# A change to a kernel

A Trainium2 kernel in Tile. Each change is traced through the code before it is run; then its result is given, and at the end why.

## The inputs

From the reference program:

~~~python
D_MODEL = 1024
BATCH = 1
SEQ = 256
DEPTH = 1
HEAD_DIM = 64
N_MOBA_HEADS = 6
N_DIFF_HEADS = 6
N_SB_HEADS = 6
DIFF_QK_DIM = HEAD_DIM // 2
MOBA_BLOCK = 256
MOBA_TOPK = 3
MOBA_Q_CHUNK = 64
Q_BLOCK = 128
D_FF = 2816
N_BRANCH = 3
LN_EPS = 1e-5
SUBLN_EPS = 1e-5
MOBA_W = N_MOBA_HEADS * HEAD_DIM
DIFF_QK_W = N_DIFF_HEADS * 2 * DIFF_QK_DIM
DIFF_V_W = N_DIFF_HEADS * HEAD_DIM
SB_W = N_SB_HEADS * HEAD_DIM
IN_SIZES = (MOBA_W, MOBA_W, MOBA_W, DIFF_QK_W, DIFF_QK_W, DIFF_V_W, SB_W, SB_W, SB_W, N_BRANCH * D_MODEL)
N_IN = 3 * MOBA_W + 2 * DIFF_QK_W + DIFF_V_W + 3 * SB_W + N_BRANCH * D_MODEL
F32 = jnp.float32
DEPTH_2 = 2
N_A_LAYERS = DEPTH_2 // 2
N_B_LAYERS = DEPTH_2 - N_A_LAYERS
CONV_WIDTH = 3
N_HEADS = 16
HEAD_DIM_2 = D_MODEL // N_HEADS
N_KV_GROUPS = 4
HEADS_PER_GROUP = N_HEADS // N_KV_GROUPS
CMP_BLOCK = 32
CMP_STRIDE = 16
CMP_HIDDEN = 4 * HEAD_DIM_2
SEL_BLOCK = 64
N_SELECT = 16
WINDOW = 512
N_KV_SLOTS = 6
QUERY_CHUNK = 32
EPS = 1e-6
def setup_inputs(seed=0):
    out = dict(first_inputs(seed))
    for name, value in second_inputs(seed + 1).items():
        if name != "x":
            out[name + "_2"] = value
    return out
def setup_inputs(seed=0):
    import zlib
    import numpy as np
    out = dict(_drawn_inputs(seed))
    spreads = {}
    factors = {'b_gate': 8.0,
     'diff_lambda': 3.325,
     'diff_subln_g': 8.0,
     'ffn_norm_2': 3.505,
     'kv_norm_2': 8.0,
     'cmp_pos_2': 2.876,
     'cmp_b1_2': 41.066,
     'k_norm_2': 8.0,
     'q_norm_2': 8.0}
    for name, (base, spread) in spreads.items():
        noise = np.random.default_rng([zlib.crc32(name.encode()), seed]).standard_normal(out[name].shape)
        drawn = base * np.exp(spread * noise) if base else spread * noise
        out[name] = __import__('jax').numpy.asarray(drawn.astype(out[name].dtype))
    for name, factor in factors.items():
        out[name] = (out[name] * factor).astype(out[name].dtype)
    return out
~~~

## The kernel

This version passes the check below. Parts that the changes do not touch are left out, as marked.

~~~python
import math
from contextlib import ExitStack
from itertools import chain, cycle
import concourse.bass as bass
import concourse.tile as tile
from concourse import mybir
from concourse.masks import make_identity
from concourse._compat import with_exitstack
F32 = mybir.dt.float32
F32R = mybir.dt.float32r
BF16 = mybir.dt.bfloat16
AF = mybir.ActivationFunctionType
OP = mybir.AluOpType
AX = mybir.AxisListType
P = 128
NT = 2
D = 1024
KD = D // P
DFF = 2816
FC = DFF // P
HD = 64
NEG = -1e30
UNIT = 1024
ALPHA = 2.0 ** 0.25
LN_EPS = 1e-5
SUBLN_EPS = 1e-5
RMS_EPS = 1e-6
LAMBDA_INIT = 0.8 - 0.6 * math.exp(-0.3 * 0)
# ... lines 29 to 34 stand in the diff
    x, ln_g, ln_b, ffn_w_gate, ffn_w_up, ffn_w_down, w_in, b_gate, diff_lambda, diff_subln_g,
    w_br_moba, w_br_diff, w_br_sb, w_out, ffn_norm_2, ffn_w_gate_up_2, ffn_w_down_2, mix_norm_2,
    conv_w_in_2, conv_w_2, conv_w_out_2, kv_norm_2, kv_w_2, cmp_pos_2, cmp_w1_2, cmp_b1_2,
    cmp_w2_2, k_norm_2, nsa_w_qg_2, q_norm_2, nsa_w_o_2, out,
):
# ... lines 40 to 43 left out
    main = ctx.enter_context(tc.tile_pool(name="main", bufs=1))
    turns = {"acc": cycle(("b0", "b1")), "tp": cycle(("b2", "b3"))}
    def bank(tag, name):
        return psum.tile([P, 512], F32, tag=tag, name=name, bufs=2)
    def acc(name="acc"):
        return bank(next(turns["acc"]), name)
    def tpb(name="tp"):
        return bank(next(turns["tp"]), name)
    def unit(src, nk, n, pool=None, bufs=6, tag=""):
# ... lines 53 to 55 left out
        hi = pool.tile([P, UNIT], F32R, tag=f"whi{tag}", name="whi", bufs=bufs)
        lo = pool.tile([P, UNIT], F32R, tag=f"wlo{tag}", name="wlo", bufs=bufs)
# ... lines 58 to 64 left out
    def units(src, n0, n, per, **kw):
        nk = src.shape[0] // P
        for k0 in range(0, nk, per):
            c = min(per, nk - k0)
            hi, lo = unit(src[k0 * P:(k0 + c) * P, n0:n0 + n], c, n, **kw)
            for j in range(c):
                yield k0 + j, hi[:, j, :], lo[:, j, :]
    def mm3(ps, s, m, start, stop, **kw):
# ... lines 73 to 99 stand in the diff
            xs = (xt[0][:, k, :], xt[1][:, k, :])
# ... lines 101 to 144 stand in the diff
        return g
# ... lines 146 to 152 stand in the diff
        mv = small(2, "mv")
        nc.vector.bn_aggr(mv, st)
        ve = small(1)
        nc.vector.tensor_scalar(ve, mv[:, 1:2], LN_EPS, None, op0=OP.add)
        rs = small(1)
        rsqrt(rs, ve, 1)
        xn = main.tile([P, D], F32, tag="xn", name="xn", bufs=2)
        for i in range(2):
            c = slice(512 * i, 512 * i + 512)
# ... lines 162 to 170 stand in the diff
        for i in range(2):
            c = slice(512 * i, 512 * i + 512)
            nc.scalar.activation(xn[:, c], h[:, t, c], AF.Square, accum_out=ss[:, i:i + 1])
# ... lines 174 to 177 left out
        rs = small(1)
# ... lines 179 to 193 left out
    def ffn(xt, wg, wu, wd, done, nd=6, tail=6, hook=None, ws=None):
        with tc.tile_pool(name="ffn", bufs=1) as fp:
            hid = {}
            ps = {}
            def hidden(f0):
                hh = [fp.tile([P, 2, 256], F32R, tag=f"hh{i}", name=f"hh{i}", bufs=4) for i in range(2)]
                for j in range(2):
                    hid[f0 + j] = [x[:, j:j + 1, :] for x in hh]
# ... lines 202 to 207 stand in the diff
                def gate(t, g):
                    sg[t] = row("sg")
                    nc.scalar.activation(sg[t], g, AF.Silu)
# ... lines 211 to 242 stand in the diff
                            c = slice(m * P, m * P + P)
# ... lines 244 to 253 stand in the diff
                nc.scalar.activation(hh[0], hb, AF.Copy)
                nc.vector.tensor_tensor(hh[1], hb, hh[0].bitcast(F32), op=OP.subtract)
            late = []
            def down(f0, n):
                for f in range(f0, f0 + n):
                    hi, lo = unit(wd[f * P:f * P + P, :], 1, D, fp, nd, "d")
# ... lines 260 to 266 left out
            for f0 in range(4, FC, 2):
# ... lines 268 to 272 left out
                if hook is not None:
                    hook(f0)
            down(*prev)
            for t in range(NT):
                for f, hi, lo in late:
# ... lines 278 to 292 stand in the diff
        def load(f0):
            if f0 == 12:
                gains.update({k: gain(ap) for k, ap in aps.items()})
# ... lines 296 to 299 left out
    ffn(xt, ffn_w_gate[0, 0], ffn_w_up[0, 0], ffn_w_down[0, 0], end0, ws=chain(head, ws),
        hook=later(g=ln_g[0, 0], b=ln_b[0, 0]))
    xt2 = new_xt()
    with tc.tile_pool(name="mix", bufs=1) as mp:
        win = w_in[0]
# ... lines 305 to 335 left out
        nc.vector.reduce_sum(lame, lamp, axis=AX.X)
        nc.scalar.activation(lame, lame, AF.Exp)
        nlam = mp.tile([P, 1], F32, name="nlam")
# ... lines 339 to 342 left out
        nc.vector.tensor_scalar(subg, subg, 1.0 - LAMBDA_INIT, None, op0=OP.mult)
        masks = mp.tile([P, 6], F32, name="masks")
        nc.vector.memset(masks, 0.0)
        for j in range(2):
# ... lines 347 to 359 stand in the diff
            def qdone(m, ps):
                s = qsc[:, 3 * i + m:3 * i + m + 1] if i < 2 else HD ** -0.5
                nc.vector.tensor_scalar(q[:, m, :], ps, s, None, op0=OP.mult)
            def kdone(m, ps):
                for j in range(per):
                    mk = masks[:, 2 + j:3 + j] if per == 4 else masks[:, j:j + 1]
                    if j % 2 == 0:
# ... lines 367 to 375 stand in the diff
            nc.tensor.matmul(ps[:, 128:384], lhsT=qh[:, 128:256], rhs=kh[:, 0:256], start=True, stop=True)
            s = mp.tile([P, 384], F32, tag="s", name="s", bufs=3)
            nm = mp.tile([P, 2], F32, tag="nm", name="nm", bufs=4)
            for t, c in ((0, slice(0, 128)), (1, slice(128, 384))):
                nc.vector.tensor_tensor_reduce(out=s[:, c], in0=ne[:, c], in1=ps[:, c], scale=-slope, scalar=3e38,
                                               op0=OP.add, op1=OP.min, accum_out=nm[:, t:t + 1])
# ... lines 382 to 393 stand in the diff
        def new_ops():
            return tpb("ops")[:, 0:390].rearrange("p (t j d) -> p t j d", t=NT, j=3)
# ... lines 396 to 438 stand in the diff
                nc.vector.tensor_scalar(ss, ss, 1.0 / HD, SUBLN_EPS, op0=OP.mult, op1=OP.add)
                rs = mp.tile([P, 6], F32, tag="ss6", name="ss6", bufs=4)
# ... lines 441 to 454 stand in the diff
                    qh, kh = q[:, hh // 2, :], k[:, hh, :]
                    ps = tpb("z")
                    nc.tensor.matmul(ps[:, 0:256], lhsT=kh[:, 0:128], rhs=qh, start=True, stop=False,
                                     skip_group_check=True)
                    nc.tensor.matmul(ps[:, 256:384], lhsT=kh[:, 128:256], rhs=qh[:, 128:256], start=False,
                                     stop=False, skip_group_check=True)
                    for c in (0, 256):
                        nc.tensor.matmul(ps[:, c:c + P], lhsT=identb, rhs=mstrictb, start=False, stop=True,
                                         skip_group_check=True)
                    nc.vector.tensor_copy(z[:, j, :], ps[:, :384])
                    nc.scalar.activation(e[:, j, :], ps[:, :384], AF.Abs)
# ... lines 466 to 473 stand in the diff
                    nc.tensor.matmul(ps[:, 256:384], lhsT=negu, rhs=e[:, j, 256:384], start=False, stop=True,
                                     skip_group_check=True)
                    nc.tensor.matmul(ps[:, 128:256], lhsT=negones, rhs=e[:, j, 256:384], start=False, stop=True,
# ... lines 477 to 482 stand in the diff
                        nc.tensor.matmul(ops[:, t, j, :], lhsT=z[:, j, c * P:c * P + P], rhs=v[:, kt, b + j, 0:64],
# ... lines 484 to 494 stand in the diff
                nc.sync.dma_start(bg, bcast_rows(b_gate[0, i, hf * 512:hf * 512 + 512], 512))
                def gdone(t, ps):
                    g = mp.tile([P, 512], F32, tag="gt", name="gt", bufs=4)
                    nc.vector.tensor_add(g, ps, bg)
# ... lines 499 to 506 stand in the diff
                for hf in range(2):
                    c = slice(hf * 512, hf * 512 + 512)
                    if i == 0:
                        nc.vector.tensor_mul(merged[t][:, c], ps[hf], gt[t, hf])
                    else:
                        nc.vector.tensor_mul(gt[t, hf], ps[hf], gt[t, hf])
# ... lines 513 to 541 stand in the diff
    def gate_up(l, i):
        w = ffn_w_gate_up_2[l, i]
        return w[:, 0:DFF], w[:, DFF:2 * DFF], ffn_w_down_2[l, i]
    xt = new_xt()
# ... lines 546 to 550 left out
    with tc.tile_pool(name="conv", bufs=1) as cp:
# ... lines 552 to 594 left out
    xt1 = new_xt()
# ... lines 596 to 600 left out
    xt_kv = new_xt()
# ... lines 602 to 608 left out
    kvp = kv_stack.enter_context(tc.tile_pool(name="kv", bufs=1))
    kraw = kvp.tile([P, 4, 528], F32, name="kraw")
    vs = kvp.tile([P, 2, NT, 4, 65], F32, name="vs")
    nc.gpsimd.memset(vs[:, :, :, :, 64:65], 1.0)
    knb = kvp.tile([P, 3, HD], F32, name="knb")
# ... lines 614 to 620 stand in the diff
                    nc.scalar.activation(kvraw[:, t], p4, AF.Copy)
                    return
                kr = kt.tile([P, 4, HD], F32, tag="kr", name="kr", bufs=2)
                nc.vector.tensor_copy(kr, p4[:, 0])
                nc.scalar.activation(vs[:, b - 1, t, :, 0:64], p4[:, 1], AF.Copy)
                sq = kt.tile([P, 4, HD], F32, tag="sqk", name="sqk", bufs=2)
                nc.scalar.activation(sq, kr, AF.Square)
                ss = kt.tile([P, 4], F32, tag="ssk", name="ssk", bufs=4)
                nc.vector.reduce_sum(ss, sq, axis=AX.X)
                nc.vector.tensor_scalar(ss, ss, 1.0 / HD, RMS_EPS, op0=OP.mult, op1=OP.add)
# ... lines 631 to 646 stand in the diff
    posr = kvp.tile([32, P], F32, name="posr")
    nc.sync.dma_start(posr, cmp_pos_2.rearrange("s (j e) d -> (s j) (e d)", e=2))
# ... lines 649 to 655 stand in the diff
        return main.tile([P, D], F32, tag="xn", name=name, bufs=2)
    def compress_in():
        posp = acc()
        nc.tensor.transpose(posp[:, 0:32], posr, ident[0:32, 0:32])
        nc.vector.tensor_copy(pos.rearrange("p a b -> p (a b)"), posp[:, 0:32])
        for s in range(2):
# ... lines 662 to 675 left out
            for g in range(4):
                for j0 in (0, 8):
                    ag = a[:, g, 2 * j0:2 * j0 + 240].rearrange("p (n j e) -> p j n e", j=8, e=2)
                    nc.vector.tensor_tensor(f[:, j0:j0 + 8, g, 0:15], ag[:, :, :, 0],
                                            pos[:, s, j0:j0 + 8, None].to_broadcast([P, 8, 15]), op=OP.add)
# ... lines 681 to 724 stand in the diff
        rms_apply(t, *rms_stat(t), gains["n"], xt_n)
    ffn(xt_f, *gate_up(1, 0), end6, nd=3, tail=3, hook=compress)
    with tc.tile_pool(name="nsa", bufs=1) as ap:
# ... lines 728 to 748 left out
        def queries(bi):
# ... lines 750 to 763 left out
            def turn(t):
                qd = qds[t]
                for j0 in (0, 4):
                    tp = tpb().rearrange("p (k n) -> p k n", k=4)
                    for j in range(4):
                        nc.tensor.transpose(tp[:, j, :], qd[:, j0 + j].rearrange("p a b -> p (a b)"), ident)
                    o = qs[bi][:, j0:j0 + 4, t * P:t * P + P]
# ... lines 771 to 778 stand in the diff
                        k == KD - 1)
                    if k == KD - 1:
# ... lines 781 to 800 left out
        nc.scalar.activation(gtm, gps, AF.Tanh, scale=0.5)
        gc = ap.tile([P, NT, 16, 3], F32, name="gc")
        tp = tpb()
        for t in range(NT):
            nc.tensor.transpose(tp[:, t * 48:t * 48 + 48], gtm[:, t * P:t * P + P], ident[0:48, 0:48])
        nc.vector.tensor_scalar(gc.rearrange("p t h b -> p (t h b)"), tp[:, 0:96], 0.5, 0.5, op0=OP.mult, op1=OP.add)
        vcb = ap.tile([P, 2, 8, HD], F32, name="vcb")
        for hf in range(2):
# ... lines 809 to 815 stand in the diff
                                 blk[:, :, None].to_broadcast([P, 8, HD]))
        go(more[1], 8)
        go(more[0], 9)
        on = [main.tile([P, D], F32, tag="gain", name="on", bufs=3) for _ in range(NT)]
        turns.update(acc=cycle(("b0",)), tp=cycle(("b2",)))
        pc = [ap.tile([P, NT, 8, 16], F32, name=f"pc{hf}") for hf in range(2)]
        state = {}
        def score(hh):
            hf, hq, g = hh // 8, hh % 8, hh // 4
# ... lines 825 to 838 left out
                nm = ap.tile([P, 2], F32, tag="nm", name="nm", bufs=6)
# ... lines 840 to 848 left out
        def turn(hh):
            for b, s in enumerate(state[hh]):
                tp = tpb()
                for j in range(3):
                    nc.tensor.transpose(tp[:, j * P:j * P + P], s[:, j * P:j * P + P], ident)
                pt = ap.tile([P, 384], F32, tag="pt", name="pt", bufs=4)
                nc.scalar.activation(pt, tp[:, 0:384], AF.Copy)
                state[hh][b] = pt
# ... lines 857 to 863 left out
            rs = ap.tile([P, NT, 2, 1], F32, tag="rs", name="rs", bufs=4)
# ... lines 865 to 873 left out
        def compressed(hf):
# ... lines 875 to 894 left out
            for t in range(NT):
# ... lines 896 to 898 left out
                c = slice(hf * 512, hf * 512 + 512)
                nc.vector.tensor_add(on[t][:, c], on[t][:, c], ps)
                yield
# ... lines 902 to 907 stand in the diff
            for hf in range(2):
                c = slice(hf * 512, hf * 512 + 512)
                us = list(units(wo[0:512], hf * 512, 512, 2))
# ... lines 911 to 921 left out
        for hh in range(17):
# ... lines 923 to 948 left out
    turns.update(acc=cycle(("b0", "b1")), tp=cycle(("b2", "b3")))
    kv_stack.close()
    xt = new_xt()
# ... lines 952 to 958 stand in the diff
            nc.vector.scalar_tensor_tensor(h[:, t, c], ps[i], 0.5, h[:, t, c], op0=OP.mult, op1=OP.add)
            nc.sync.dma_start(out[0, t * P:t * P + P, c], h[:, t, c])
    ffn(xt, *gate_up(1, 1), end8)
# ... lines 962 to 965 left out
_OUTS = [((1, 256, 1024), 'float32')]
# ... lines 967 to 973 left out
    arrays, args = {}, []
# ... lines 975 to 984 left out
    got = tuple(r.results[0][f"out_{i}_dram"] for i in range(len(_OUTS)))
    return got[0]
~~~

## The check

Each version is built for the chip and then run in the instruction-level simulator with its race detector on. The run must end, and the outputs must be finite and agree with the reference within bounds. A version can fail by a data race, a semaphore race, a deadlock, NaN or inf, wrong values, a read of memory that it has not written, or a refusal by the build. The simulator fills memory that was never written with NaN and refuses most reads of bytes that still belong to an earlier tile. Tile gives a tile its slot at its first write; tiles of one tag take their slots in the order in which the code first writes them, while other ready work may be reordered; a deadlock over slots is found when the kernel is built. The race detector takes semaphore waits and drains, with what follows from them, as order. Queue order serves between TensorE's matmuls and transposes, except in the row-tile case below; on another engine it does not order a compute instruction's write after an earlier compute instruction's read, whatever the distance. It also counts as data races, when nothing orders them, two engines on one PSUM bank and 32-partition quadrant, reads included; two matmuls from different row tiles of one tiling mode into one bank and quadrant; and two Pool instructions in which different Q7 cores both read or both write the same 16 partitions, the cores being counted from each operand's start partition. A wait on an engine's compute instruction covers its earlier compute instructions. Most reads of SBUF or PSUM bytes last written under another tensor's name are refused, padding included.

## Change 1, to the kernel above

~~~diff
--- before.py
+++ after.py
@@ -29,6 +29,24 @@
 SLOPES = [2.0 ** (-8.0 * i / 12.0) for i in range(1, 13)]
 def bcast_rows(ap, n, parts=P):
     return bass.AP(tensor=ap.tensor, offset=ap.offset, ap=[[0, parts], [1, n]])
+class Turned(list):
+    def __init__(self, parts):
+        super().__init__(parts)
+        self.pending = {}
+    def need(self, *tiles):
+        for t in tiles:
+            for turn in self.pending.pop(t, ()):
+                turn()
+def run(steps):
+    for _ in steps:
+        pass
+def weave(steps, others, rate):
+    due = 0.0
+    for _ in steps:
+        due += rate
+        while due >= 1:
+            next(others, None)
+            due -= 1
 @with_exitstack
 def hybrid_blocks(
     ctx: ExitStack, tc: tile.TileContext,
@@ -73,27 +91,34 @@
         nc.tensor.matmul(ps, lhsT=s[0], rhs=m[0], start=start, stop=False, **kw)
         nc.tensor.matmul(ps, lhsT=s[0], rhs=m[1], start=False, stop=False, **kw)
         nc.tensor.matmul(ps, lhsT=s[1], rhs=m[0], start=False, stop=stop, **kw)
-    def project(xt, src, n0, n, done, per=2, t_outer=False, ws=None):
+    def projecting(xt, src, n0, n, done, per=2, t_outer=False, ws=None):
         nk = src.shape[0] // P
         ws = units(src, n0, n, per) if ws is None else ws
         def step(ps, t, k, hi, lo):
             mm3(ps[:, :n], (xt[0][:, k, t * P:t * P + P], xt[1][:, k, t * P:t * P + P]), (hi, lo), k == 0, k == nk - 1)
+            if k == nk - 1:
+                done(t, ps)
+        xt.need(0)
         if t_outer:
             ws = list(ws)
             for t in range(NT):
+                xt.need(t)
                 ps = acc()
                 for w in ws:
                     step(ps, t, *w)
-                done(t, ps)
+                    yield
         else:
             ps = [acc() for _ in range(NT)]
             for w in ws:
                 for t in range(NT):
+                    xt.need(t)
                     step(ps[t], t, *w)
-            for t in range(NT):
-                done(t, ps[t])
-    def project_t(xt, src, n0, nm, done, per=2):
+                    yield
+    def project(*args, **kw):
+        run(projecting(*args, **kw))
+    def projecting_t(xt, src, n0, nm, done, per=2):
         nk = src.shape[0] // P
+        xt.need(0, 1)
         banks = [acc() for _ in range((nm + 1) // 2)]
         ps = [banks[m // 2][:, (m % 2) * 256:(m % 2) * 256 + 256] for m in range(nm)]
         for k, hi, lo in units(src, n0, nm * P, per):
@@ -101,44 +126,62 @@
             for m in range(nm):
                 c = slice(m * P, m * P + P)
                 mm3(ps[m], (hi[:, c], lo[:, c]), xs, k == 0 and m % 2 == 0, k == nk - 1, skip_group_check=True)
-        for m in range(nm):
-            done(m, ps[m])
+                if k == nk - 1:
+                    done(m, ps[m])
+            yield
+    def project_t(*args, **kw):
+        run(projecting_t(*args, **kw))
     def wide_step(ps, t, xs, k, hi, lo, first, last):
         for h in range(2):
             c = slice(h * 512, h * 512 + 512)
             mm3(ps[t, h], (xs[0][:, k, t * P:t * P + P], xs[1][:, k, t * P:t * P + P]), (hi[:, c], lo[:, c]),
                 first, last)
-    def project_wide(xt, src, done, tail=4, bank=None):
+    def projecting_wide(xt, src, done, lead=0, tail=4, bank=None, k0=0):
         nk = src.shape[0] // P
         ps = {(t, h): (bank or tpb)() for t in range(NT) for h in range(2)}
-        late = []
-        for k, hi, lo in units(src, 0, D, 1):
-            if k < nk - tail:
+        ws = units(src, 0, D, 1)
+        held = []
+        xt.need(0)
+        for k, hi, lo in ws:
+            if k < lead or k >= nk - tail:
+                held.append((k, hi, lo))
+            else:
                 for t in range(NT):
-                    wide_step(ps, t, xt, k, hi, lo, k == 0, k == nk - 1)
-            else:
-                late.append((k, hi, lo))
-        for t in range(NT):
-            for k, hi, lo in late:
-                wide_step(ps, t, xt, k, hi, lo, k == 0, k == nk - 1)
-            done(t, (ps[t, 0], ps[t, 1]))
+                    xt.need(t)
+                    wide_step(ps, t, xt, k0 + k, hi, lo, k == 0, k == nk - 1)
+                    yield
+            if held and k in (lead - 1, nk - 1):
+                for t in range(NT):
+                    xt.need(t)
+                    for u in held:
+                        wide_step(ps, t, xt, k0 + u[0], *u[1:], u[0] == 0, u[0] == nk - 1)
+                        yield
+                    if k == nk - 1:
+                        done(t, (ps[t, 0], ps[t, 1]))
+                held = []
+    def project_wide(*args, **kw):
+        run(projecting_wide(*args, **kw))
     ident = const.tile([P, P], F32)
     make_identity(nc, ident)
     mhalf = const.tile([P, 16], F32)
     nc.vector.memset(mhalf, -0.5)
     def rsqrt(o, v, n):
         nc.gpsimd.tensor_tensor(o, v, mhalf[:v.shape[0], :n], op=OP.pow)
-    def to_xt(src, t, xt, nk=KD, k1=0):
-        for k0 in range(0, nk, 4):
-            c = min(4, nk - k0)
-            tp = tpb()[:, :c * P].rearrange("p (k n) -> p k n", k=c)
-            for j in range(c):
-                nc.tensor.transpose(tp[:, j, :], src[:, (k0 + j) * P:(k0 + j + 1) * P], ident)
-            o = [x[:, k1 + k0:k1 + k0 + c, t * P:t * P + P] for x in xt]
-            nc.scalar.activation(o[0], tp, AF.Copy)
-            nc.vector.tensor_tensor(o[1], tp, o[0].bitcast(F32), op=OP.subtract)
+    def to_xt(src, t, xt, nk=KD, k1=0, then=None):
+        def turn():
+            for k0 in range(0, nk, 4):
+                c = min(4, nk - k0)
+                tp = tpb()[:, :c * P].rearrange("p (k n) -> p k n", k=c)
+                for j in range(c):
+                    nc.tensor.transpose(tp[:, j, :], src[:, (k0 + j) * P:(k0 + j + 1) * P], ident)
+                o = [x[:, k1 + k0:k1 + k0 + c, t * P:t * P + P] for x in xt]
+                nc.scalar.activation(o[0], tp, AF.Copy)
+                nc.vector.tensor_tensor(o[1], tp, o[0].bitcast(F32), op=OP.subtract)
+            if then is not None:
+                then()
+        xt.pending.setdefault(t, []).append(turn)
     def new_xt():
-        return tuple(main.tile([P, KD, 256], F32R, tag=f"xt{i}", name=f"xt{i}", bufs=2) for i in range(2))
+        return Turned(main.tile([P, KD, 256], F32R, tag=f"xt{i}", name=f"xt{i}", bufs=2) for i in range(2))
     def gain(ap):
         g = main.tile([P, D], F32, tag="gain", name="gain", bufs=3)
         nc.sync.dma_start(g, bcast_rows(ap, D))
@@ -146,7 +189,7 @@
     h = main.tile([P, NT, D], F32, name="h")
     def small(n, name="st", bufs=8):
         return main.tile([P, n], F32, tag=f"{name}{n}", name=name, bufs=bufs)
-    def layer_norm(t, g, b, xt, keep_scaled=True):
+    def layer_norm(t, g, b, xt):
         st = small(12, "bn")
         for i in range(2):
             nc.vector.bn_stats(st[:, 6 * i:6 * i + 6], h[:, t, 512 * i:512 * i + 512])
@@ -162,9 +205,8 @@
             nc.vector.scalar_tensor_tensor(xn[:, c], h[:, t, c], mv[:, 0:1], g[:, c], op0=OP.subtract, op1=OP.mult)
             nc.vector.scalar_tensor_tensor(h[:, t, c], xn[:, c], rs, b[:, c], op0=OP.mult, op1=OP.add)
         if xt is not None:
-            to_xt(h[:, t, :], t, xt)
-        if keep_scaled:
-            nc.scalar.activation(h[:, t, :], h[:, t, :], AF.Copy, scale=ALPHA)
+            to_xt(h[:, t, :], t, xt,
+                  then=lambda: nc.scalar.activation(h[:, t, :], h[:, t, :], AF.Copy, scale=ALPHA))
     def rms_stat(t):
         ss = small(2, "ss")
         xn = main.tile([P, D], F32, tag="xn", name="xn", bufs=2)
@@ -202,6 +244,7 @@
                 return hh
             def row(name):
                 return fp.tile([P, 512], F32, tag=name, name=name, bufs=2)
+            turns = []
             def first():
                 sg, hb = {}, {}
                 hh = [hidden(0), hidden(2)]
@@ -211,32 +254,33 @@
                 def up(t, u):
                     hb[t] = row("hb")
                     nc.vector.tensor_mul(hb[t], u, sg[t])
-                    tp = tpb().rearrange("p (k n) -> p k n", k=4)
-                    for j in range(4):
-                        nc.tensor.transpose(tp[:, j, :], hb[t][:, j * P:j * P + P], ident)
-                    for i in range(2):
-                        o = [x[:, :, t * P:t * P + P] for x in hh[i]]
-                        nc.scalar.activation(o[0], tp[:, 2 * i:2 * i + 2], AF.Copy)
-                        nc.vector.tensor_tensor(o[1], tp[:, 2 * i:2 * i + 2], o[0].bitcast(F32), op=OP.subtract)
-                if ws is not None:
-                    project(xt, wg, 0, 512, gate, ws=ws)
-                    project(xt, wu, 0, 512, up)
-                elif nd < 4:
-                    project(xt, wg, 0, 512, gate, t_outer=True)
+                    def turn():
+                        tp = tpb().rearrange("p (k n) -> p k n", k=4)
+                        for j in range(4):
+                            nc.tensor.transpose(tp[:, j, :], hb[t][:, j * P:j * P + P], ident)
+                        for i in range(2):
+                            o = [x[:, :, t * P:t * P + P] for x in hh[i]]
+                            nc.scalar.activation(o[0], tp[:, 2 * i:2 * i + 2], AF.Copy)
+                            nc.vector.tensor_tensor(o[1], tp[:, 2 * i:2 * i + 2], o[0].bitcast(F32), op=OP.subtract)
+                    turns.append(turn)
+                if ws is not None or nd < 4:
+                    project(xt, wg, 0, 512, gate, t_outer=ws is None, ws=ws)
                     project(xt, wu, 0, 512, up)
                 else:
-                    sides = [(list(units(wg, 0, 512, 2)), gate),
-                             (list(units(wu, 0, 512, 2, pool=fp, bufs=nd, tag="d")), up)]
+                    xt.need(0)
+                    sides = []
                     for t in range(NT):
-                        for us, end in sides:
+                        xt.need(t)
+                        for i, (w, end) in enumerate(((wg, gate), (wu, up))):
+                            if t == 0:
+                                sides.append(list(units(w, 0, 512, 2, **(dict(pool=fp, bufs=nd, tag="d") if i else {}))))
                             b = acc()
-                            for k, hi, lo in us:
+                            for k, hi, lo in sides[i]:
                                 mm3(b, (xt[0][:, k, t * P:t * P + P], xt[1][:, k, t * P:t * P + P]), (hi, lo),
                                     k == 0, k == KD - 1)
                             end(t, b)
             def block(f0):
-                bank = {}
-                def side(w, name):
+                def side(w):
                     b = acc()
                     for k, hi, lo in units(w, f0 * P, 256, 4):
                         for m in range(2):
@@ -244,10 +288,11 @@
                             mm3(b[:, m * 256:m * 256 + 256], (hi[:, c], lo[:, c]), (xt[0][:, k, :], xt[1][:, k, :]),
                                 k == 0 and m == 0, k == KD - 1, skip_group_check=True)
                     return b
-                g = side(wg, "g")
                 sg = row("sg")
-                nc.scalar.activation(sg, g, AF.Silu)
-                u = side(wu, "u")
+                nc.scalar.activation(sg, side(wg), AF.Silu)
+                while turns:
+                    turns.pop(0)()
+                u = side(wu)
                 hb = row("hb")
                 nc.vector.tensor_mul(hb, u, sg)
                 hh = [x.rearrange("p m n -> p (m n)") for x in hidden(f0)]
@@ -278,15 +323,14 @@
                     wide_step(ps, t, hid[f], 0, hi, lo, f == 0, f == FC - 1)
                 done(t, (ps[t, 0], ps[t, 1]))
     xt = new_xt()
-    ws = units(ffn_w_gate[0, 0], 0, 512, 2)
-    for hf in range(2):
-        c = slice(hf * 512, hf * 512 + 512)
-        nc.sync.dma_start(h[:, 0, c], x[0, 0:P, c])
-    head = [next(ws)]
-    nc.sync.dma_start(h[:, 1, :], x[0, P:2 * P, :])
+    ws = units(ffn_w_gate[0, 0], 0, 512, 1)
+    head = []
     for t in range(NT):
-        to_xt(h[:, t, :], t, xt)
-        nc.gpsimd.tensor_scalar(h[:, t, :], h[:, t, :], ALPHA, None, op0=OP.mult)
+        for hf in range(2):
+            c = slice(hf * 512, hf * 512 + 512)
+            nc.sync.dma_start(h[:, t, c], x[0, t * P:t * P + P, c])
+            head.append(next(ws))
+        to_xt(h[:, t, :], t, xt, then=lambda t=t: nc.gpsimd.tensor_scalar(h[:, t, :], h[:, t, :], ALPHA, None, op0=OP.mult))
     xt1 = new_xt()
     gains = {}
     def later(**aps):
@@ -347,13 +391,13 @@
             nc.vector.memset(masks[64 * j:64 * j + 64, j:j + 1], 1.0)
         for j in range(4):
             nc.vector.memset(masks[32 * j:32 * j + 32, 2 + j:3 + j], 1.0)
-        def qkv(i, first):
+        def qkv(i, first, got):
             c0 = 1152 * i
             v = mp.tile([P, NT, 6, 65], F32, tag="v", name="v", bufs=2)
             nc.gpsimd.memset(v[:, :, :, 64:65], 1.0)
             def vdone(t, ps):
                 nc.vector.tensor_copy(v[:, t, :, 0:64], ps[:, :384].rearrange("p (h d) -> p h d", h=6))
-            project(xt1, win, c0 + 768, 384, vdone, t_outer=first)
+            yield from projecting(xt1, win, c0 + 768, 384, vdone, t_outer=first)
             q = mp.tile([P, 3, 256], F32, tag="q", name="q", bufs=2)
             per = 4 if i == 1 else 2
             k = mp.tile([P, 3 * per, 256], F32, tag=f"k{per}", name="k", bufs=1)
@@ -367,9 +411,9 @@
                         nc.scalar.activation(k[:, per * m + j, :], ps, AF.Copy, scale=mk)
                     else:
                         nc.vector.tensor_scalar(k[:, per * m + j, :], ps, mk, None, op0=OP.mult)
-            project_t(xt1, win, c0, 3, qdone)
-            project_t(xt1, win, c0 + 384, 3, kdone)
-            return q, k, v
+            yield from projecting_t(xt1, win, c0, 3, qdone)
+            yield from projecting_t(xt1, win, c0 + 384, 3, kdone)
+            got[i] = q, k, v
         def scores(qh, kh, slope, sums=None):
             ps = tpb("s")
             nc.tensor.matmul(ps[:, 0:128], lhsT=qh[:, 0:128], rhs=kh[:, 0:128], start=True, stop=True)
@@ -382,12 +426,14 @@
                 kw = {} if sums is None else {"accum_out": sums[:, t:t + 1]}
                 nc.scalar.activation(s[:, c], s[:, c], AF.Exp, bias=nm[:, t:t + 1], scale=-1.0, **kw)
             return s
-        def values(s, ops, j, v, hh, w):
+        def turned(s):
             tp = tpb()
             for b in range(3):
                 nc.tensor.transpose(tp[:, b * P:b * P + P], s[:, b * P:b * P + P], ident)
-            pt = mp.tile([P, 384], F32, tag="pt", name="pt", bufs=3)
+            pt = mp.tile([P, 384], F32, tag="pt", name="pt", bufs=2)
             nc.scalar.activation(pt, tp[:, :384], AF.Copy)
+            return pt
+        def values(pt, ops, j, v, hh, w):
             for b, t, kt in ((0, 0, 0), (1, 1, 0), (2, 1, 1)):
                 nc.tensor.matmul(ops[:, t, j, 0:w], lhsT=pt[:, b * P:b * P + P], rhs=v[:, kt, hh, 0:w],
                                  start=j == 0 and b == 0, stop=b != 1, skip_group_check=True)
@@ -396,43 +442,45 @@
         def o_tile():
             return mp.tile([P, NT, 6, HD], F32, tag="o", name="o", bufs=1)
         def new_ot():
-            return tuple(mp.tile([P, 3, 256], F32R, tag=f"ot{i}", name=f"ot{i}", bufs=2) for i in range(2))
-        def attend_moba(q, k, v):
-            o = o_tile()
-            ot = new_ot()
-            for half in range(2):
-                ops = new_ops()
-                for j in range(3):
-                    hh = 3 * half + j
-                    values(scores(q[:, hh // 2, :], k[:, hh, :], SLOPES[2 * hh]), ops, j, v, hh, 65)
+            return Turned(mp.tile([P, 3, 256], F32R, tag=f"ot{i}", name=f"ot{i}", bufs=2) for i in range(2))
+        def heads(weigh, v, w, end):
+            s, ops = {}, None
+            for hh in range(7):
+                pt = turned(s.pop(hh - 1)) if hh > 0 else None
+                if hh < 6:
+                    s[hh] = weigh(hh)
+                yield
+                if hh > 0:
+                    if (hh - 1) % 3 == 0:
+                        ops = new_ops()
+                    values(pt, ops, (hh - 1) % 3, v, hh - 1, w)
+                    if hh % 3 == 0:
+                        end(ops, hh - 3)
+                    yield
+        def attend_moba(o, q, k, v):
+            def end(ops, h0):
                 rs = mp.tile([P, NT, 3, 1], F32, tag="rs", name="rs", bufs=4)
                 nc.vector.reciprocal(rs, ops[:, :, :, 64:65])
                 for t in range(NT):
-                    nc.vector.tensor_mul(o[:, t, 3 * half:3 * half + 3], ops[:, t, :, 0:64],
-                                         rs[:, t].to_broadcast([P, 3, HD]))
+                    nc.vector.tensor_mul(o[:, t, h0:h0 + 3], ops[:, t, :, 0:64], rs[:, t].to_broadcast([P, 3, HD]))
+            yield from heads(lambda hh: scores(q[:, hh // 2, :], k[:, hh, :], SLOPES[2 * hh]), v, 65, end)
+        def attend_diff(o, q, k, v):
+            def weigh(hh):
+                sm = mp.tile([P, 2, NT], F32, tag="sm", name="sm", bufs=4)
+                s = [scores(q[:, hh // 2, :], k[:, 2 * hh + i, :], SLOPES[2 * hh + 1], sm[:, i]) for i in range(2)]
+                nc.vector.reciprocal(sm, sm)
+                nc.vector.tensor_scalar(sm[:, 1], sm[:, 1], nlam, None, op0=OP.mult)
+                for t, c in ((0, slice(0, 128)), (1, slice(128, 384))):
+                    nc.vector.tensor_scalar(s[0][:, c], s[0][:, c], sm[:, 0, t:t + 1], None, op0=OP.mult)
+                    nc.vector.scalar_tensor_tensor(s[0][:, c], s[1][:, c], sm[:, 1, t:t + 1], s[0][:, c],
+                                                   op0=OP.mult, op1=OP.add)
+                return s[0]
+            def end(ops, h0):
+                for t in range(NT):
+                    nc.vector.tensor_copy(o[:, t, h0:h0 + 3], ops[:, t, :, 0:64])
+            yield from heads(weigh, v, 64, end)
             for t in range(NT):
-                to_xt(o[:, t].rearrange("p h d -> p (h d)"), t, ot, nk=3)
-            return ot
-        def attend_diff(q, k, v):
-            o = o_tile()
-            ot = new_ot()
-            for half in range(2):
-                ops = new_ops()
-                for j in range(3):
-                    hh = 3 * half + j
-                    sm = mp.tile([P, 2, NT], F32, tag="sm", name="sm", bufs=4)
-                    s = [scores(q[:, hh // 2, :], k[:, 2 * hh + i, :], SLOPES[2 * hh + 1], sm[:, i]) for i in range(2)]
-                    nc.vector.reciprocal(sm, sm)
-                    nc.vector.tensor_scalar(sm[:, 1], sm[:, 1], nlam, None, op0=OP.mult)
-                    for t, c in ((0, slice(0, 128)), (1, slice(128, 384))):
-                        nc.vector.tensor_scalar(s[0][:, c], s[0][:, c], sm[:, 0, t:t + 1], None, op0=OP.mult)
-                        nc.vector.scalar_tensor_tensor(s[0][:, c], s[1][:, c], sm[:, 1, t:t + 1], s[0][:, c],
-                                                       op0=OP.mult, op1=OP.add)
-                    values(s[0], ops, j, v, hh, 64)
-                for t in range(NT):
-                    nc.vector.tensor_copy(o[:, t, 3 * half:3 * half + 3], ops[:, t, :, 0:64])
-            for t in range(NT):
-                sq = mp.tile([P, 6, HD], F32, tag="on", name="on", bufs=1)
+                sq = mp.tile([P, 6, HD], F32, tag="s", name="sq", bufs=3)
                 nc.vector.tensor_mul(sq, o[:, t], o[:, t])
                 ss = mp.tile([P, 6], F32, tag="ss6", name="ss6", bufs=4)
                 nc.vector.reduce_sum(ss, sq, axis=AX.X)
@@ -441,14 +489,10 @@
                 rsqrt(rs, ss, 6)
                 nc.vector.tensor_mul(o[:, t], o[:, t], rs[:, :, None].to_broadcast([P, 6, HD]))
                 nc.vector.tensor_mul(o[:, t], o[:, t], subg[:, None, :].to_broadcast([P, 6, HD]))
-                to_xt(o[:, t].rearrange("p h d -> p (h d)"), t, ot, nk=3)
-            return ot
-        def attend_sb(q, k, v):
-            o = o_tile()
-            ot = new_ot()
+        def attend_sb(o, q, k, v):
             nb = 2
-            for b in range(0, 6, nb):
-                z = mp.tile([P, nb, 384], F32, tag="z", name="z", bufs=1)
+            def logits(b):
+                z = mp.tile([P, nb, 384], F32, tag="z", name="z", bufs=2)
                 e = mp.tile([P, nb, 384], F32, tag="e", name="e", bufs=1)
                 for j in range(nb):
                     hh = b + j
@@ -466,8 +510,9 @@
                 nc.scalar.activation(e, e, AF.Exp, scale=-1.0)
                 nc.scalar.activation(e, e, AF.Ln, bias=1.0)
                 nc.vector.scalar_tensor_tensor(e, z, 0.0, e, op0=OP.max, op1=OP.add)
+                return z, e
+            def tails(z, e):
                 for j in range(nb):
-                    hh = b + j
                     ps = tpb("tail")
                     nc.tensor.matmul(ps[:, 0:256], lhsT=negu, rhs=e[:, j, 0:256], start=True, stop=False,
                                      skip_group_check=True)
@@ -477,6 +522,7 @@
                                      skip_group_check=True)
                     nc.vector.tensor_add(z[:, j, :], ps[:, :384], z[:, j, :])
                 nc.scalar.activation(z, z, AF.Exp)
+            def products(b, z):
                 ops = tpb("ops")[:, 0:256].rearrange("p (t j d) -> p t j d", t=NT, j=nb)
                 for j in range(nb):
                     for c, t, kt in ((0, 0, 0), (1, 1, 0), (2, 1, 1)):
@@ -484,11 +530,19 @@
                                          start=j == 0 and c == 0, stop=c != 1, skip_group_check=True)
                 for t in range(NT):
                     nc.vector.tensor_copy(o[:, t, b:b + nb, :], ops[:, t])
-            for t in range(NT):
-                to_xt(o[:, t].rearrange("p h d -> p (h d)"), t, ot, nk=3)
-            return ot
-        def gates(i):
-            gt = {}
+            last = None
+            for b in range(0, 6, nb):
+                z, e = logits(b)
+                yield
+                if last is not None:
+                    products(*last)
+                yield
+                tails(z, e)
+                yield
+                last = b, z
+            products(*last)
+            yield
+        def gates(i, gt):
             for hf in range(2):
                 c0 = i * D + hf * 512
                 bg = mp.tile([P, 512], F32, tag="bg", name="bg", bufs=1)
@@ -499,8 +553,7 @@
                     nc.scalar.activation(g, g, AF.Tanh, scale=0.5)
                     nc.vector.tensor_scalar(g, g, 0.5, 0.5, op0=OP.mult, op1=OP.add)
                     gt[t, hf] = g
-                project(xt1, win, 3456 + c0, 512, gdone)
-            return gt
+                yield from projecting(xt1, win, 3456 + c0, 512, gdone)
         merged = [main.tile([P, D], F32, tag="xn", name="merged", bufs=2) for _ in range(NT)]
         def branch(i, ot, w, gt):
             def bdone(t, ps):
@@ -513,29 +566,37 @@
                         nc.vector.tensor_add(merged[t][:, c], merged[t][:, c], gt[t, hf])
                 if i == 2:
                     to_xt(merged[t], t, xt2)
-            project_wide(ot, w, bdone, 3, acc)
-        a = qkv(0, True)
-        ot0 = attend_moba(*a)
-        a = qkv(1, False)
-        ot1 = attend_diff(*a)
-        a = qkv(2, False)
-        gt = gates(0)
-        branch(0, ot0, w_br_moba[0], gt)
-        ot2 = attend_sb(*a)
-        gt = gates(1)
-        branch(1, ot1, w_br_diff[0], gt)
-        gt = gates(2)
-        branch(2, ot2, w_br_sb[0], gt)
+            yield from projecting_wide(ot, w, bdone, tail=3, bank=acc)
+        def side(i, w):
+            gt = {}
+            yield from gates(i, gt)
+            yield from branch(i, ots[i], w, gt)
+        got = {}
+        ots = {}
+        run(qkv(0, True, got))
+        def attend(i, steps, rest, rate):
+            o = o_tile()
+            weave(steps(o, *got[i]), rest, rate)
+            run(rest)
+            ots[i] = new_ot()
+            for t in range(NT):
+                to_xt(o[:, t].rearrange("p h d -> p (h d)"), t, ots[i], nk=3)
+            ots[i].need(0, 1)
+        attend(0, attend_moba, qkv(1, False, got), 2.5)
+        attend(1, attend_diff, qkv(2, False, got), 2.5)
+        last = {}
+        attend(2, attend_sb, chain(side(0, w_br_moba[0]), side(1, w_br_diff[0]), gates(2, last)), 9)
+        run(branch(2, ots[2], w_br_sb[0], last))
     xt = new_xt()
     g1, b1 = gain(ln_g[0, 1]), gain(ln_b[0, 1])
     def end1(t, ps):
         add_whole(t, ps)
         layer_norm(t, g1, b1, xt)
-    project_wide(xt2, w_out[0], end1)
+    project_wide(xt2, w_out[0], end1, lead=4)
     xt1 = new_xt()
     def end2(t, ps):
         add_half(t, ps)
-        layer_norm(t, gains["g"], gains["b"], None, keep_scaled=False)
+        layer_norm(t, gains["g"], gains["b"], None)
         rms_apply(t, *rms_stat(t), gains["n"], xt1)
     ffn(xt, ffn_w_gate[0, 1], ffn_w_up[0, 1], ffn_w_down[0, 1], end2,
         hook=later(g=ln_g[0, 2], b=ln_b[0, 2], n=ffn_norm_2[0, 0]))
@@ -614,7 +675,8 @@
     nc.sync.dma_start(knb.rearrange("p a b -> p (a b)"), bcast_rows(k_norm_2, 3 * HD))
     kvraw = kvp.tile([P, NT, 2, 4, HD], F32, name="kvraw")
     with tc.tile_pool(name="kvt", bufs=1) as kt:
-        for b in range(3):
+        behind = []
+        for b in (1, 2, 0):
             def kvdone(t, ps):
                 p4 = ps.rearrange("p (s g d) -> p s g d", s=2, g=4)
                 if b == 0:
@@ -631,16 +693,22 @@
                 rs = kt.tile([P, 4], F32, tag="ssk", name="ssk", bufs=4)
                 rsqrt(rs, ss, 4)
                 nc.vector.tensor_mul(kr, kr, rs[:, :, None].to_broadcast([P, 4, HD]))
-                kd = kt.tile([P, 4, 2, HD], F32, tag="kd", name="kd", bufs=2)
+                kd = kt.tile([P, 4, 2, HD], F32, tag="kd", name="kd", bufs=4)
                 nc.vector.tensor_mul(kd, kr[:, :, None, :].to_broadcast([P, 4, 2, HD]),
                                      knb[:, b:b + 1, None, :].to_broadcast([P, 4, 2, HD]))
-                tp = tpb().rearrange("p (g n) -> p g n", g=4)
-                for g in range(4):
-                    nc.tensor.transpose(tp[:, g, :], kd[:, g].rearrange("p a b -> p (a b)"), ident)
-                c = 272 + t * P if b == 1 else P - t * P
-                nc.scalar.activation(kraw[:, :, c:c + P], tp, AF.Copy)
-            project(xt_kv, kv_w_2, b * 512, 512, kvdone, t_outer=b == 0)
-            if b == 0:
+                def turn(b=b):
+                    tp = tpb().rearrange("p (g n) -> p g n", g=4)
+                    for g in range(4):
+                        nc.tensor.transpose(tp[:, g, :], kd[:, g].rearrange("p a b -> p (a b)"), ident)
+                    c = 272 + t * P if b == 1 else P - t * P
+                    nc.scalar.activation(kraw[:, :, c:c + P], tp, AF.Copy)
+                behind.append(turn)
+            steps = projecting(xt_kv, kv_w_2, b * 512, 512, kvdone, t_outer=b == 1)
+            ready, behind = behind, []
+            for i, _ in enumerate(steps):
+                if i >= 5 and ready:
+                    ready.pop(0)()
+            if b == 1:
                 xt_f = new_xt()
                 for t in range(NT):
                     rms_apply(t, main.tile([P, D], F32, tag="xn", name="xn", bufs=2), rs_kv[t], gains["n"], xt_f)
@@ -649,7 +717,8 @@
     pos = kvp.tile([P, 2, 16], F32, name="pos")
     w2 = kvp.tile([P, 2, 2, HD], F32, name="w2")
     nc.sync.dma_start(w2, cmp_w2_2.rearrange("s (c p) d -> p s c d", p=P))
-    h1t = [kvp.tile([P, 2, 4, 16], F32, name=f"h1t{s}") for s in range(2)]
+    h1t = kvp.tile([P, 2, 2, 4, 16], F32, name="h1t")
+    hp = []
     fs = new_xt()
     fs = [x.rearrange("p a b -> p (a b)").rearrange("p (s j n) -> p s j n", s=2, j=16) for x in fs]
     def wide_tile(name):
@@ -681,44 +750,54 @@
             f3 = f.rearrange("p j g n -> p j (g n)")
             nc.scalar.activation(fs[0][:, s], f3, AF.Copy)
             nc.vector.tensor_tensor(fs[1][:, s], f3, fs[0][:, s].bitcast(F32), op=OP.subtract)
-    def compress_mm(s):
-        b1b = kvp.tile([64, 256], F32, tag="b1b", name="b1b", bufs=1)
-        nc.sync.dma_start(b1b, bcast_rows(cmp_b1_2[s], 256, 64))
-        hp = acc()[0:64, 0:256]
-        for k, hi, lo in units(cmp_w1_2[s], 0, 256, 4):
-            mm3(hp, (fs[0][:, s, k, :], fs[1][:, s, k, :]), (hi, lo), k == 0, k == 15)
-        h1 = kvp.tile([64, 256], F32, tag="h1", name="h1", bufs=1)
-        nc.vector.tensor_add(h1, hp, b1b)
+    def compress_mm():
+        hp.append(acc()[0:64, :])
+        for parts in zip(*(units(cmp_w1_2[s], 0, 256, 4) for s in range(2))):
+            for s, (k, hi, lo) in enumerate(parts):
+                mm3(hp[0][:, s * 256:s * 256 + 256], (fs[0][:, s, k, :], fs[1][:, s, k, :]), (hi, lo),
+                    k == 0 and s == 0, k == 15, skip_group_check=True)
+    def compress_out():
+        b1b = kvp.tile([64, 512], F32, name="b1b")
+        nc.sync.dma_start(b1b, bcast_rows(cmp_b1_2, 512, 64))
+        h1 = kvp.tile([64, 512], F32, name="h1")
+        nc.vector.tensor_add(h1, hp[0], b1b)
         nc.scalar.activation(h1, h1, AF.Gelu_apprx_tanh)
+        yield
         tp = acc()
+        for s in range(2):
+            for c in range(2):
+                nc.tensor.transpose(tp[:, c * P + s * 64:c * P + s * 64 + 64],
+                                    h1[:, s * 256 + c * P:s * 256 + c * P + P], ident[0:64, 0:64])
+        nc.vector.tensor_copy(h1t.rearrange("p c s g n -> p (c s g n)"), tp[:, 0:256])
+        yield
+        kp = acc()[0:64, 0:64]
         for c in range(2):
-            nc.tensor.transpose(tp[:, c * 64:c * 64 + 64], h1[:, c * P:c * P + P], ident[0:64, 0:64])
-        nc.vector.tensor_copy(h1t[s].rearrange("p c g n -> p (c g n)"), tp[:, 0:128])
-        if s == 0:
-            kp = acc()[0:64, 0:64]
-            for c in range(2):
-                nc.tensor.matmul(kp, lhsT=h1t[0][:, c].rearrange("p g n -> p (g n)"), rhs=w2[:, 0, c, :],
-                                 start=c == 0, stop=c == 1)
-            sq = kvp.tile([64, 64], F32, name="sqc")
-            nc.scalar.activation(sq, kp, AF.Square)
-            ss = kvp.tile([64, 1], F32, name="ssc")
-            nc.vector.reduce_sum(ss, sq, axis=AX.X)
-            nc.vector.tensor_scalar(ss, ss, 1.0 / HD, RMS_EPS, op0=OP.mult, op1=OP.add)
-            rs = kvp.tile([64, 1], F32, name="rsc")
-            rsqrt(rs, ss, 1)
-            kc = kvp.tile([64, 2, HD], F32, name="kc")
-            for e in range(2):
-                nc.vector.scalar_tensor_tensor(kc[:, e, :], kp, rs, knb[0:64, 0, :], op0=OP.mult, op1=OP.mult)
-            tp = acc()
-            nc.tensor.transpose(tp[:, 0:64], kc.rearrange("p a b -> p (a b)"), ident[0:64, 0:64])
-            nc.vector.tensor_copy(kraw[:, :, 256:272], tp[:, 0:64].rearrange("p (g n) -> p g n", g=4))
+            nc.tensor.matmul(kp, lhsT=h1t[:, c, 0].rearrange("p g n -> p (g n)"), rhs=w2[:, 0, c, :],
+                             start=c == 0, stop=c == 1)
+        sq = kvp.tile([64, 64], F32, name="sqc")
+        nc.scalar.activation(sq, kp, AF.Square)
+        ss = kvp.tile([64, 1], F32, name="ssc")
+        nc.vector.reduce_sum(ss, sq, axis=AX.X)
+        nc.vector.tensor_scalar(ss, ss, 1.0 / HD, RMS_EPS, op0=OP.mult, op1=OP.add)
+        rs = kvp.tile([64, 1], F32, name="rsc")
+        rsqrt(rs, ss, 1)
+        kc = kvp.tile([64, 2, HD], F32, name="kc")
+        for e in range(2):
+            nc.vector.scalar_tensor_tensor(kc[:, e, :], kp, rs, knb[0:64, 0, :], op0=OP.mult, op1=OP.mult)
+        yield
+        tp = acc()
+        nc.tensor.transpose(tp[:, 0:64], kc.rearrange("p a b -> p (a b)"), ident[0:64, 0:64])
+        nc.vector.tensor_copy(kraw[:, :, 256:272], tp[:, 0:64].rearrange("p (g n) -> p g n", g=4))
+    out_steps = compress_out()
     mix = later(n=mix_norm_2[1])
     def compress(f0):
         mix(f0)
         if f0 == 4:
             compress_in()
-        elif f0 in (8, 10):
-            compress_mm((f0 - 8) // 2)
+        elif f0 == 8:
+            compress_mm()
+        elif f0 > 8:
+            next(out_steps, None)
     xt_n = new_xt()
     def end6(t, ps):
         add_half(t, ps)
@@ -771,8 +850,10 @@
                     nc.scalar.activation(o, tp, AF.Copy, scale=qg)
                     nc.vector.scalar_tensor_tensor(o[64:128], tp[64:128], qg[64:128], o[64:128].bitcast(F32),
                                                    op0=OP.mult, op1=OP.subtract)
+            xt_n.need(0)
             us = list(units(wq, bi * 512, 512, 2))
             for t in range(NT):
+                xt_n.need(t)
                 ps = acc()
                 for k, hi, lo in us:
                     mm3(ps, (xt_n[0][:, k, t * P:t * P + P], xt_n[1][:, k, t * P:t * P + P]), (hi, lo), k == 0,
@@ -809,7 +890,7 @@
             vp = acc()[:, 0:64]
             for c in range(2):
                 rp = ap.tile([P, 2, 4, 16], F32, tag="rp", name="rp", bufs=2)
-                nc.vector.tensor_copy(rp, h1t[1][:, c, 2 * hf:2 * hf + 2, None, :].to_broadcast([P, 2, 4, 16]))
+                nc.vector.tensor_copy(rp, h1t[:, c, 1, 2 * hf:2 * hf + 2, None, :].to_broadcast([P, 2, 4, 16]))
                 nc.tensor.matmul(vp, lhsT=rp.rearrange("p a b n -> p (a b n)"), rhs=w2[:, 1, c, :], start=c == 0,
                                  stop=c == 1)
             nc.vector.tensor_mul(vcb[:, hf], vp[:, None, :].to_broadcast([P, 8, HD]),
@@ -902,6 +983,7 @@
             for t in range(NT):
                 c = slice(hf * 512, hf * 512 + 512)
                 to_xt(on[t][:, c], t, ot, nk=4, k1=4 * hf)
+                ot.need(t)
                 yield
         wo = nsa_w_o_2[0]
         def first_out():
@@ -952,7 +1034,7 @@
     def end7(t, ps):
         add_whole(t, ps)
         rms_apply(t, *rms_stat(t), gn6, xt)
-    project_wide([x[:, 4:8] for x in ot], wo[512:1024], end7)
+    project_wide(ot, wo[512:1024], end7, k0=4)
     def end8(t, ps):
         for i in range(2):
             c = slice(512 * i, 512 * i + 512)
~~~

### Trace

1. Hunks in order.
- `Turned`, `run`, `weave`: Python helpers; deferred transposes are kept per `t`.
- `projecting`, `projecting_t`, `projecting_wide` become generators; `done` moves into the last k step; `lead`, `k0` added. PSUM tags b0/b1 (`acc`), b2/b3 (`tpb`), bufs 2 each; weight tags `whi`/`wlo`, bufs 6.
- `to_xt` is deferred until `need`; the ALPHA scaling of `h` moves into `then`.
- `ffn`: local `turns`, deferred `hb` transposes, lazy `sides`.
- Head load: per 1, four units in `head`.
- Attention is woven with projections; `pt` bufs 2, `sq` on tag `s`, `z` bufs 2, tag `on` dropped.
- `project_wide(..., lead=4)` for `w_out`.
- kv loop order (1, 2, 0), deferred `turn`, `kd` bufs 4.
- `compress_mm` puts both s in one `acc` bank; `compress_out` is staged; `h1t` is merged.
- nsa: `need` calls; `k0=4`.

2. Does the local `turns = []` break `acc`/`tpb`? Those close over the outer dict and only the ffn closures see the list. No.

3. Is every `xt` read preceded by `need`? `projecting`, `projecting_t`, `projecting_wide`, the `sides` path and `queries` call it. `block` has none, but `first` has turned both tiles. `ot.need` requires `ot` to be a `Turned`; its creation lines are left out. The gate projection, in lines 781 to 800, is left out. `fs = new_xt()` is only iterated.

4. Is `h` scaled before it is next updated? For the head, `then` runs at `need(t)` in the gate projection, well before `end0`. For `end0`, `xt1` is turned in `qkv(0)`, before `end1`. For `end1`, `xt` is turned in the next `first`, before `end2`. `then` follows the transposes that read `h`, so the order holds.

5. Deferred sources on tag `xn` (bufs 2).
- `merged[t]` is turned by `xt.need(0)` and, in the lead block at k=3, `need(1)`. Both precede `end1`, whose `layer_norm` takes new `xn` tiles.
- `end2` takes two `xn` tiles per t, if `rms_apply` writes into the one from `rms_stat`: L0, R0, L1, R1. R0 and R1 stay pending. L1 takes L0's free slot; R1 takes L1's slot after its reads. Two slots suffice.
- In the kv loop b=1 has `t_outer` and turns both `xt_kv` tiles before the two `xt_f` sources are written. Those stay pending until the ffn's `first`, which precedes `compress_in` and its `wide_tile`.
- Lines 552 to 608 are left out, so the conv and `xt_kv` counts cannot be formed.

6. `w_out` projection on `tpb`. Four `ps` tiles are declared, filling b2 and b3 twice each. `need(0)` makes two `tp` tiles, written and released first. At k=3, t=0 writes ps[0,0] and ps[0,1], one on b2 and one on b3; `need(1)` uses the second slot of b2 and b3 and releases them; then ps[1,*] take those slots. Weights: 4 held, then k=4..7 held (tail 4); slots 6, the first four released after the lead block. `done` defers its transposes, so no fifth `tpb` tile is needed. For `k0=4`: nk=4, tail 4, all held, xs index 4..7, `ot` already turned.

7. ffn PSUM and rows. The down accumulators `ps` are created in left-out lines; deferred turns run in `block(4)` after the gate side. `hb[0]`, `hb[1]` hold both slots until those turns, and the block's `hb` is written after them. `sg` of `block(4)` needs a slot of sg[0]/sg[1], read by the earlier `tensor_mul`. `hh` first writes: hidden(0), hidden(2) in turn 0, then hidden(4): three of 4. Whether `down(0, ...)` comes before `block(4)` is decided in lines 260 to 272, left out. The `sides` path: 4 gate units of 6, 4 up units of nd=6, accumulators alternate b0, b1. Head path: units 0 to 3, streamed per k, `need(1)` after step k=0.

8. Woven `heads`, moba. `tpb` alternates b2, b3. hh0: scores b2. hh1: tp b3, scores b2, ops b3 (held). hh2: tp b2, scores b3, second slot. hh3: tp b2, scores b3, end releases ops. hh4: tp b2, s b3, ops b2. Each tag holds at most one long tile plus a short one. The woven projections use `acc` only, unless `need` fires; `xt1` is already turned. `ops` bank: `start` only at j=0, b=0, and no other tile shares it. `pt`: written, read in the same trip, 2 slots fine.

9. Tag `s`, bufs 3, diff. hh0 writes s0, s1; s1 is released after weigh. hh1: `turned(s0)` is emitted first, then two new tiles. Live at most three. `sq` is [P,6,64] = 384 floats, the same size, fully written before `reduce_sum`. `k`: tag k2 (bufs 1) serves i=0 and i=2; qkv(2) is woven with diff, which uses k4, and moba is finished. `q`, `v` bufs 2: tile 2 replaces tile 0, finished. `v` memset precedes use.

10. `o` bufs 1: `ots[i].need(0, 1)` turns it before the next `o` is written. `ot` bufs 2: ots[2] needs ots[0]'s slot; `run(rest)` emits branch 0 first.

11. Stick-breaking pipeline. logits(0) writes z0, e0; tails(0) reads e0; logits(2) writes z1 and the new e; products(0) reads z0; logits(4) takes z0's slot afterwards. Closed. Woven chain: `gt` bufs 4; side 0 writes four, branch 0 reads them; side 1 likewise; gates(2) writes four held for the last branch. Branch takes four `acc` tiles, after gates' `ps` are released; with nk=3, tail 3, all held, `ots` pending empty. `gdone` closes over `bg` and runs within its hf. In `projecting_t`, `done(0)` now reads bank 0 before m=1's last matmuls into the same bank; the builder serializes same-bank pairs of engines within one tile, these matmuls carry `skip_group_check=True`, and on the hardware a synchronised mid-group read is allowed by the Trainium skill, "PSUM — Partial Sum Buffer".

12. kv loop. `ready, behind = behind, []` runs before the generator, and `kvdone` appends to the new list. b=1 leaves two turns; b=2 has 16 steps and pops at i=5, 6; b=0 pops b=2's two and adds none. `turn(b=b)` binds b; `t`, `kd` are per call. `kd`: four tiles, bufs 4.

13. `compress_mm`. One bank, partitions 0:64, columns 0:256 and 256:512; `start` only on k=0, s=0, so s=1 overwrites cleared bits. `zip` holds two units at a time of 6. `hp` holds one `acc` slot from hook 8 to hook 10: block(10) takes two tiles, one per tag, and a slot is free in each. Hooks f0=10, 12, 14, 16 run all four stages. `kp` is written and read within one stage. Transpose columns c·128+s·64 match `p (c s g n)`; `bcast_rows(cmp_b1_2, 512, 64)` reads 2×256 contiguous values. `mix(12)` still loads the gain.

14. Space. mix pool per partition: `z` +3072 B, `pt` −1536, `on` −1536: net zero. kvp: `b1b`, `h1` +2048 B beside an nd=3 ffn; kvt: `kd` +4096 B. The total cannot be formed.

15. Weighing. No printed line gives a fault. The riskiest new access is the lead block of `w_out` on four `tpb` tiles, closed by `xt.need(t)` running before ps[1,*] are first written. Remaining risks are slot cycles or unturned reads in left-out lines, and SBUF space. The forecast is a pass.

Verdict before the run: it passes the check (chance of passing: 62 in 100).

### Result

The version passed the check.

## Why change 1 passed

A near version was refused by the build:

~~~text
ValueError: Not enough space for pool "mix" with 85.75 kb per partition, max_allocated=0 in MemoryType.SB. There was 78.03125 kb per partition left
  Pool allocated at kernel.py:343
  line 1066, in kernel: hybrid_blocks(tc, *args)
~~~

From that version to this one (the hunks that bear on the fault; 10 others are left out):

~~~diff
--- before.py
+++ after.py
@@ -427,5 +431,5 @@
             for b in range(3):
                 nc.tensor.transpose(tp[:, b * P:b * P + P], s[:, b * P:b * P + P], ident)
-            pt = mp.tile([P, 384], F32, tag="pt", name="pt", bufs=3)
+            pt = mp.tile([P, 384], F32, tag="pt", name="pt", bufs=2)
             nc.scalar.activation(pt, tp[:, :384], AF.Copy)
             return pt
@@ -439,5 +443,5 @@
             return mp.tile([P, NT, 6, HD], F32, tag="o", name="o", bufs=1)
         def new_ot():
-            return Turned(mp.tile([P, 3, 256], F32R, tag=f"ot{i}", name=f"ot{i}", bufs=3) for i in range(2))
+            return Turned(mp.tile([P, 3, 256], F32R, tag=f"ot{i}", name=f"ot{i}", bufs=2) for i in range(2))
         def heads(weigh, v, w, end):
             s, ops = {}, None
@@ -481,5 +481,5 @@
             yield from heads(weigh, v, 64, end)
             for t in range(NT):
-                sq = mp.tile([P, 6, HD], F32, tag="on", name="on", bufs=1)
+                sq = mp.tile([P, 6, HD], F32, tag="s", name="sq", bufs=3)
                 nc.vector.tensor_mul(sq, o[:, t], o[:, t])
                 ss = mp.tile([P, 6], F32, tag="ss6", name="ss6", bufs=4)
@@ -579,16 +575,16 @@
         ots = {}
         run(qkv(0, True, got))
-        ots[0] = new_ot()
-        rest = qkv(1, False, got)
-        weave(attend_moba(*got[0], ots[0]), rest, 2.5)
-        run(rest)
-        ots[1] = new_ot()
-        rest = qkv(2, False, got)
-        weave(attend_diff(*got[1], ots[1]), rest, 2.5)
-        run(rest)
-        ots[2] = new_ot()
-        rest = chain(side(0, w_br_moba[0]), side(1, w_br_diff[0]), gates(2, last := {}))
-        weave(attend_sb(*got[2], ots[2]), rest, 9)
-        run(rest)
+        def attend(i, steps, rest, rate):
+            o = o_tile()
+            weave(steps(o, *got[i]), rest, rate)
+            run(rest)
+            ots[i] = new_ot()
+            for t in range(NT):
+                to_xt(o[:, t].rearrange("p h d -> p (h d)"), t, ots[i], nk=3)
+            ots[i].need(0, 1)
+        attend(0, attend_moba, qkv(1, False, got), 2.5)
+        attend(1, attend_diff, qkv(2, False, got), 2.5)
+        last = {}
+        attend(2, attend_sb, chain(side(0, w_br_moba[0]), side(1, w_br_diff[0]), gates(2, last)), 9)
         run(branch(2, ots[2], w_br_sb[0], last))
     xt = new_xt()
~~~

The tightest place is SBUF space in pool "mix". The near version asked for 85.75 kb per partition with 78.03125 kb left, 7.71875 KiB (7904 B) too much. The rule comes from the code and the message: each tag costs its `bufs` times its largest tile, and the build refuses a pool that does not fit.

Three allocation lines differ, per partition:
- `pt` bufs 3 to 2 saves 384 × 4 = 1536 B.
- `ot0`, `ot1` bufs 3 to 2 saves 2 × 3 × 256 × 4 = 6144 B.
- `sq` moved from tag `on` to tag `s` saves 6 × 64 × 4 = 1536 B.

That is 9216 B, so the pool likely needs 76.75 KiB, with 1312 B to spare if the space left is unchanged. Any one saving undone would overflow (not run). Against the kernel before the change, the cuts on `pt` and `on` pay for the second `z` slot, 3072 B.

Two `ot` slots suffice because `attend` emits all of `rest`, which holds branch 0's reads of `ots[0]`, through `weave` and `run(rest)` before `ots[i] = new_ot()` and its `need(0, 1)`.

On a chip. No chip run of this version is shown, and a pass in the simulator leaves that open.

The trace in hindsight. Steps 14 and 10 decided it: mix nets to zero (+3072, −1536, −1536), and branch 0's reads of `ots[0]` are emitted first. Step 10 names the wrong line for this: `weave` draws 10 × 9 = 90 steps of `rest`, and `side(0, ...)` takes the first 38, so `weave` emits branch 0, not `run(rest)`; the order it claims holds. Step 15 named the `w_out` lead block as riskiest; the margin in mix, 1312 B by the count above, was the nearer risk.

Step 8's bank walk holds on a recount: hh0 b2; hh1 b3, b2, ops b3; hh2 b2, b3; hh3 b2, b3; hh4 b2, b3, ops b2, given a b2 start, which is a guess.

Steps 3, 5, 7 and 14 rested on left-out lines. The pass settles space and slot cycles at the build, and unturned reads in the simulator.

To carry over. When a change raises `bufs` to weave stages in a pool that is nearly full, add up each tag's bytes times `bufs` before and after. For every tag kept small, check that the readers of the oldest tile are emitted before the first write of the tile that needs its slot.
